# A change to a kernel

A Trainium2 kernel in raw Bass for eight cores. Each change is traced through the code before it is run; then its result is given, and at the end why.

## The inputs

From the reference program:

~~~python
D_MODEL = 1024
BATCH = 8
SEQ = 2048
DEPTH = 1
DEC_BATCH = 128
DEC_SEQ = 1
PAST_LEN = 16384
PAGE_SIZE = 128
D_CONV = D_MODEL
CONV_WIDTH = 31
D_POOL = D_MODEL
POOL_WINDOWS = (2, 4, 8, 16)
POOL_GROUPS = len(POOL_WINDOWS)
POOL_GW = D_POOL // POOL_GROUPS
POOL_MAX = 16
D_FF = ((8 * D_MODEL // 3 + 127) // 128) * 128
N_MOD = 9
D_IN = 2 * D_CONV + D_POOL + 2 * D_MODEL
DN_ALPHA = (2.0 * DEPTH) ** 0.25
DN_BETA = (8.0 * DEPTH) ** -0.25
FFN_RES = 0.5
LN_EPS = 1e-5
kernel_name = "gated_conv_pool_macaron_decoder_step"
def setup_inputs(seed: int = 0) -> dict:
    key = jax.random.key(seed)
    ks = jax.random.split(key, 32)
    f32 = jnp.float32
    def nrm(k, shape, scale):
        return jax.random.normal(k, shape, f32) * scale
    def gain(k, shape):
        return 1.0 + 0.05 * jax.random.normal(k, shape, f32)
    L = DEPTH
    return {
        "x_prompt": nrm(ks[0], (BATCH, SEQ, D_MODEL), 1.0),
        "x_sample": nrm(ks[1], (DEC_BATCH, DEC_SEQ, D_MODEL), 1.0),
        "state_conv": nrm(ks[2], (L, DEC_BATCH, CONV_WIDTH - 1, D_CONV), 0.5),
        "state_pool": nrm(ks[3], (L, DEC_BATCH, POOL_MAX - 1, D_POOL), 1.0),
        "c_prompt": nrm(ks[4], (BATCH, D_MODEL), 1.0),
        "c_sample": nrm(ks[5], (DEC_BATCH, D_MODEL), 1.0),
        "w_ada": nrm(ks[6], (L, D_MODEL, N_MOD * D_MODEL), 0.5 * D_MODEL ** -0.5),
        "b_ada": nrm(ks[7], (L, N_MOD * D_MODEL), 0.01),
        "ffn1_w_in": nrm(ks[8], (L, D_MODEL, 2 * D_FF), D_MODEL ** -0.5),
        "ffn1_w_out": nrm(ks[9], (L, D_FF, D_MODEL), DN_BETA * D_FF ** -0.5),
        "ln1_g": gain(ks[10], (L, D_MODEL)),
        "ln1_b": nrm(ks[11], (L, D_MODEL), 0.02),
        "w_in": nrm(ks[12], (L, D_MODEL, D_IN), D_MODEL ** -0.5),
        "conv_w": nrm(ks[13], (L, CONV_WIDTH, D_CONV), CONV_WIDTH ** -0.5),
        "conv_b": nrm(ks[14], (L, D_CONV), 0.02),
        "conv_ln_g": gain(ks[15], (L, D_CONV)),
        "conv_ln_b": nrm(ks[16], (L, D_CONV), 0.02),
        "w_conv_out": nrm(ks[17], (L, D_CONV, D_MODEL), D_CONV ** -0.5),
        "pool_w": nrm(ks[18], (L, POOL_GROUPS, POOL_GW, POOL_GW), POOL_GW ** -0.5),
        "pool_scale": 1.0 + 0.1 * jax.random.normal(ks[19], (L, D_POOL), f32),
        "w_pool_out": nrm(ks[20], (L, D_POOL, D_MODEL), D_POOL ** -0.5),
        "w_out": nrm(ks[21], (L, D_MODEL, D_MODEL), DN_BETA * D_MODEL ** -0.5),
        "ln2_g": gain(ks[22], (L, D_MODEL)),
        "ln2_b": nrm(ks[23], (L, D_MODEL), 0.02),
        "ffn2_w_in": nrm(ks[24], (L, D_MODEL, 2 * D_FF), D_MODEL ** -0.5),
        "ffn2_w_out": nrm(ks[25], (L, D_FF, D_MODEL), DN_BETA * D_FF ** -0.5),
        "ln3_g": gain(ks[26], (L, D_MODEL)),
        "ln3_b": nrm(ks[27], (L, D_MODEL), 0.02),
    }
~~~

## The kernel

This version passes the check below. Parts that the changes do not touch are left out, as marked.

~~~python
import numpy as np
from contextlib import ExitStack
import concourse.bass as bass
import concourse.mybir as mybir
from concourse.bass_utils import run_bass_kernel_spmd
F32 = mybir.dt.float32
BF16 = mybir.dt.bfloat16
AF = mybir.ActivationFunctionType
ALU = mybir.AluOpType
AX = mybir.AxisListType
D = 1024
KC = 8
DFF = 2816
FC = 22
NP = 1024
SW = 16
# ... lines 17 to 21 left out
SLOT = 4096
NQ = 4
NM = 256
NG = 32
# ... lines 26 to 32 left out
MIXER_RUN = 2048
# ... lines 34 to 39 left out
        self.W = w
        self.NB = nb
        self.tiles = [(c, nb) for c in range(0, w, nb)]
        self.nt = len(self.tiles)
        self.s = w > NP
GA = Grp("a", 1044, 348)
GB = Grp("b", 1024, 512)
# ... lines 47 to 53 left out
    def mark(self, *keys, step=1):
        self.n += step
        for k in keys:
            self.at[k] = self.n
        return self.sem, step
    def wait_ge(self, e, key):
        v = self.known.get(key, 0) if not self.known else self.known[key]
        if self.met.get(id(e), 0) < v:
            self.met[id(e)] = v
            e.wait_ge(self.sem, v)
# ... lines 64 to 66 left out
def emit(tables):
    nc = bass.Bass("TRN2", target_bir_lowering=False)
    def din(name, shape):
        return nc.dram_tensor(name, list(shape), F32, kind="ExternalInput").ap()
    def dout(name, shape):
        return nc.dram_tensor(name, list(shape), F32, kind="ExternalOutput").ap()
    def dscr(name, shape, dt):
        return nc.dram_tensor(name, list(shape), dt, kind="Internal").ap()
# ... lines 75 to 83 left out
    ffn_in_w = [din("ffn1_w_in", [11, 128, SLOT]), din("ffn2_w_in", [11, 128, SLOT])]
    ffn_out_w = [din("ffn1_w_out", [KC, 128, FC * 128]), din("ffn2_w_out", [KC, 128, FC * 128])]
# ... lines 86 to 96 left out
    y_d = {"a": dout("y_a", [KC, 128, NP + SW]), "b": dout("y_b", [KC, 128, NP])}
# ... lines 98 to 108 left out
    with es:
        def sb(name, shape, dt=F32):
            return es.enter_context(nc.sbuf_tensor(name, list(shape), dt))
# ... lines 112 to 124 left out
        h_t = {"a": sb("hA", [128, KC, GA.W], BF16), "b": sb("hB", [128, KC, GB.W], BF16)}
        VB = sb("VB", [128, KC * GA.W])
        VS = sb("VS", [128, NG * (GHAL + NM)], BF16)
        ring = sb("ring", [128, NSLOT, SLOT], BF16)
        scr = [sb("scr0", [128, GA.W]), sb("scr1", [128, GA.W])]
        XS = sb("XS", [128, 3, GA.W])
        mean_sb = sb("mean_sb", [128, GA.W])
        rstd_sb = sb("rstd_sb", [128, GA.W])
        R = sb("R", [128, 22976], BF16)
# ... lines 134 to 136 left out
        gls = sb("gls", [128, KC, SW])
        ups = sb("ups", [128, KC, SW])
        ctx = sb("ctx", [128, KC, SW])
        mpv = sb("mpv", [128, KC, SW])
        csb = sb("csb", [128, KC, SW])
# ... lines 142 to 144 left out
        ps = es.enter_context(nc.psum_tensor("ps", [128, 8, 512], F32))
        def hid(g, j):
            return R[:, j * g.W:(j + 1) * g.W]
# ... lines 148 to 155 left out
        xs_bf = XS[:, :, :].rearrange("p s n -> p (s n)").bitcast(BF16)
        toep = [xs_bf[:, i * 1152:(i + 1) * 1152] for i in range(5)] + [
            poolw[:, :, :, :].rearrange("p a b n -> p (a b n)")[:, 0:1152], cwv[:, :, :].rearrange("p g n -> p (g n)")]
# ... lines 159 to 166 stand in the diff
        hflat = h_t["a"][:, :, :].rearrange("p c n -> p (c n)")
# ... lines 168 to 179 left out
        class Quad:
            def __init__(self, g, hh, tbufs, other, xb, yb, cb):
# ... lines 182 to 185 left out
                H, W = self.H, 2 * self.H
# ... lines 187 to 254 left out
        def paced(st, u):
            if u <= DETOUR:
                return 1 if u < (GB if st == "f2a" else GA).nt else 0
# ... lines 258 to 272 stand in the diff
        signals = {}
        def signal(name):
            if name not in signals:
                signals[name] = Signal(es.enter_context(nc.semaphore(name)), tables.get(name, {}))
            return signals[name]
        P = signal("pe_acc")
        A = signal("act_out")
        V = signal("dve_out")
        def DM(name):
            return signal("d_" + name)
# ... lines 283 to 293 left out
            return sorted(range(5), key=lambda i: max((s - n) % NSLOT for s in ring_slots(i)))
# ... lines 295 to 300 stand in the diff
            return (2 * j + b + 4 * t) % 8
        def load_x(e, t, odd):
            a, z = tile_cols(t)
            for i in range(odd, KC, 2):
                e.dma_start(out=chunk(VB, GA, i)[:, a:z], in_=x_d["a"][i][:, a:z]).then_inc(*DM("s_x%d%d" % (i, t)).mark(0, step=16))
# ... lines 306 to 311 stand in the diff
        class Steps:
            def __init__(self):
                self.gens = []
            def add(self, g):
                self.gens.append(g)
            def step(self, n=1):
                for _ in range(n):
                    while self.gens:
                        try:
                            next(self.gens[0])
                            break
                        except StopIteration:
                            self.gens.pop(0)
            def drain(self):
                while self.gens:
                    self.step()
        def tensor_program(e):
# ... lines 329 to 342 left out
            def ada(i, w=None, direct=None):
                key = ("ada", i)
                if direct is None:
                    wsig(key, 0).wait_ge(e, key)
                    wsig(key, 1).wait_ge(e, key)
                    v = wv(key, KC, 512)
                else:
                    DM("s_a%d" % i).wait_ge(e, key)
                A.wait_ge(e, "cT")
                bk = 6 + i % 2
                take([bk], V, ("mod", i))
                ins = None
                for m in range(4):
                    for k in range(KC):
                        lt = v[:, k] if direct is None else kn(direct[k // 4], 512)[:, k % 4]
                        ins = e.matmul(ps[:, bk, m * 17:(m + 1) * 17], lt[:, m * 128:(m + 1) * 128], cT[:, k, :],
                                       start=(k == 0), stop=(k == KC - 1))
                ins.then_inc(*P.mark(key, ("lo", key), ("hi", key)))
# ... lines 361 to 376 left out
            def early(j, i0, i1):
                key = ("f1a", j // 2)
                v = wv(key, KC, 512)
                for b in range(2):
                    o = b * 256 + (j % 2) * 128
                    if i0 == 0:
                        take_group(b, GA, (A, V)[b], ("keep", j, b))
                    ins = None
                    for k in range(i0, i1):
                        wsig(key, k // 4).wait_ge(e, key)
                        for t in range(GA.nt):
                            hpre_ready(k, t)
                        ins = mmk(bank(b, GA), v[:, k, o:o + 128], hp(k), k, KC)
                    if i1 == KC:
                        ins.then_inc(*P.mark(("early", j, b)))
# ... lines 392 to 395 left out
            def first(j, b, t, k0, k1):
# ... lines 397 to 402 left out
                for k in range(k0, k1):
                    wsig(key, k // 4).wait_ge(e, key)
                    hpre_ready(k, t)
                    ins = mmk([(ps[:, bk, 0:GA.NB], t * GA.NB, GA.NB)], v[:, k, o:o + 128], hp(k), k, KC)
                if k1 == KC:
# ... lines 408 to 414 stand in the diff
                        i = 2 * j + b
# ... lines 416 to 420 left out
                    if j % 2:
                        ins.then_inc(*P.mark(("shift", j // 2), ("lo", key), ("hi", key)))
            def ffn_in(g, st, ln, hook, b0=0):
                hh = h_t[g.name]
                for blk in range(b0, FC // 2):
                    key = (st, blk)
                    v = wv(key, KC, 512)
                    for jj in range(2):
                        j = 2 * blk + jj
                        for b in range(2):
                            take_group(b, g, *((A, ("z", st, j)), (V, ("hid", st, j)))[b])
                            o = b * 256 + jj * 128
                            for k in range(KC):
                                if k % 4 == 0:
                                    wsig(key, k // 4).wait_ge(e, key)
                                if j == 2 * b0 and b == 0:
                                    h_ready(g, ln, k)
                                ins = mmk(bank(b, g), v[:, k, o:o + 128], hh[:, k, :], k, KC)
                                if k == 3 and jj and b:
                                    ins.then_inc(*P.mark(("lo", key)))
                            ins.then_inc(*P.mark(("gu", st, j, b), *([("hi", key)] if jj and b else [])))
                        hook(j)
            def winograd(g, q, st, ln, hook):
# ... lines 444 to 483 left out
                def p6(u):
# ... lines 485 to 608 left out
            def mixer(st, g, ln):
# ... lines 610 to 621 left out
                bg.drain()
# ... lines 623 to 640 left out
                bg.drain()
# ... lines 642 to 646 left out
            def tail(g, st, fin):
                n = TPARTS[2][1]
                c0 = TPARTS[2][0]
# ... lines 650 to 662 left out
                for part, (r0, rn) in enumerate(TPARTS):
                    for oc in range(KC):
                        v = wsl[oc].rearrange("p (k n) -> p k n", n=128)
                        bk = 3 * (oc % 2) + part if part < 2 else TBANK[oc % 3]
                        DM("wt%d" % oc).wait_ge(e, 0)
                        take([bk], V, ("v", st + str(part), oc))
                        for k in range(FC):
                            V.wait_ge(e, ("hid", fin, k))
                            ins = e.matmul(ps[:, bk, 0:rn], v[:, k, :], hid(g, k)[:, r0:r0 + rn],
                                           start=(k == 0), stop=(k == FC - 1))
# ... lines 673 to 680 stand in the diff
                stat(KC - 2)
                stat(KC - 1)
            ada(2)
            for j, b in EPAIRS:
                first(j, b, 0, 0, 4)
            ada(3)
            for j, b in EPAIRS:
                first(j, b, 0, 4, 8)
# ... lines 689 to 700 stand in the diff
                bg.step(paced("f1b", u))
                if u in ADA_F1B:
                    ada(ADA_F1B[u])
            winograd(GB, Q1, "f1b", "0b", hook_f1b)
            bg.drain()
# ... lines 706 to 720 left out
            bg.drain()
# ... lines 722 to 724 left out
            bg.drain()
            tail(GB, "t", "f2b")
        def scalar_program(e):
            bg = Steps()
            def act(out, in_, func, *keys, bias=0.0, scale=1.0):
                e.activation(out=out, in_=in_, func=func, bias=bias, scale=scale).then_inc(*A.mark(*keys))
            def rsqrt(g, name, tiles):
                r0, rn = tiles[0][0], sum(n for _, n in tiles)
# ... lines 733 to 740 left out
            def ln(g, name, bname, mod, tiles, behind, bk=6):
                hh = h_t[g.name]
                r0, rn = tiles[0][0], sum(n for _, n in tiles)
                for sig, key in behind:
                    sig.wait_ge(e, key)
                for i, (c0, n) in enumerate(tiles):
                    P.wait_ge(e, ("st", name, i))
                    act(mean_sb[:, c0:c0 + n], ps[:, bk, 0:n], AF.Copy, ("ms", name, i))
# ... lines 749 to 754 stand in the diff
                yield
                for k in range(KC + 2):
                    c = k - 1
                    if 0 <= c < KC:
                        v = chunk(VB, g, c)[:, r0:r0 + rn]
                        V.wait_ge(e, ("lnv", name, c))
                        act(v, v, AF.Identity, ("lnb", name, c), bias=pv(bname, c))
                        if mod is not None:
                            A.wait_ge(e, ("lnb", name, c))
                            mod_wait(e, (mod, c), (mod + 1, c))
                            act(hh[:, c, 0:NP], v[:, 0:NP], AF.Identity, ("h", name, c), bias=modp(mod, c), scale=modp(mod + 1, c))
                    yield
            def ffn_in(g, st, behind, hook, b0=0):
                for sig, key in behind:
                    sig.wait_ge(e, key)
                for j in range(2 * b0, FC):
                    z = scr[j % 2][:, 0:g.W]
# ... lines 772 to 779 stand in the diff
                log, exp = detour
# ... lines 781 to 819 left out
            def keep(j):
                P.wait_ge(e, ("early", j, 0))
                act(P3(pre[2 * j], GA), pb(0, GA), AF.Copy, ("keep", j, 0))
# ... lines 823 to 828 left out
            def scaled(t, *cs_):
                a, z = tile_cols(t)
                z = min(z, NP)
                for c in cs_:
                    x_ready(e, c, t)
                    mod_wait(e, (1, c))
# ... lines 835 to 845 stand in the diff
                V.wait_ge(e, ("cacc", st))
                act(cms, ps[:, 6, 0:NM], AF.Copy, ("cms", st))
                act(crs, ps[:, 6, 0:NM], AF.Square, ("crs", st))
# ... lines 849 to 859 left out
                for k in range(NG // 2 + 1):
                    u = k - 1
                    if u >= 0:
                        c = u // 2
                        for t in range(2):
                            gi = 2 * u + t
# ... lines 866 to 870 left out
                            act(slst[:, c % 4, gi % 4, :], conv[:, gi, :], AF.Silu, ("cs", st, gi),
                                bias=cpv[:, 2, gi:gi + 1], scale=cpv[:, 1, gi:gi + 1])
# ... lines 873 to 889 left out
            def mixer(st, g, behind, other):
# ... lines 891 to 900 left out
                bg.drain()
                def conv_unit(u):
# ... lines 903 to 914 left out
                    for t in range(2):
                        gi = 2 * u + t
# ... lines 917 to 946 left out
                bg.drain()
# ... lines 948 to 957 left out
            wsig(("ada", 3), 1).wait_ge(e, ("ada", 3))
# ... lines 959 to 962 left out
            keep_first(0)
# ... lines 964 to 976 stand in the diff
                mod_wait(e, (0, c), (1, c))
                act(h_t["b"][:, c, 0:NP], XS[:, c % 2, 0:NP], AF.Identity, ("h", "0b", c), bias=modp(0, c), scale=modp(1, c))
            V.wait_ge(e, ("hid", "f1a", FC - 1))
            for oc in range(KC):
                if oc < 7:
                    square(GA, "o1a", oc)
                if oc == 0:
                    h0b(0)
# ... lines 985 to 991 stand in the diff
                P.wait_ge(e, ("fold", n))
                if n < 8:
                    V.wait_ge(e, ("lnv", "1a", 7))
# ... lines 995 to 997 left out
            V.wait_ge(e, ("hid", "f1b", FC - 1))
# ... lines 999 to 1010 left out
            bg.drain()
            V.wait_ge(e, ("hid", "f2a", FC - 1))
# ... lines 1013 to 1016 left out
            bg.drain()
            V.wait_ge(e, ("hid", "f2b", FC - 1))
            hh = h_t["b"]
            for part, (r0, rn) in enumerate(TPARTS):
                st = "t%d" % part
                for oc in range(KC):
                    v = chunk(VB, GB, oc)[:, r0:r0 + rn]
                    V.wait_ge(e, ("v", st, oc))
                    if part < 2:
                        if oc == 2:
                            V.wait_ge(e, ("ls", st, 1))
                        if oc < 2 and part == 1:
# ... lines 1029 to 1042 stand in the diff
            V.wait_ge(e, "tvar")
            act(rstd_sb[:, c0:c0 + n], rstd_sb[:, c0:c0 + n], AF.Ln, "tln", bias=epsT[:, 1:2])
            A.wait_ge(e, "tln")
            act(rstd_sb[:, c0:c0 + n], rstd_sb[:, c0:c0 + n], AF.Exp, "trstd", scale=-0.5)
            V3 = VB[:, 0:KC * NP].rearrange("p (c n) -> p c n", n=NP)[:, :, c0:c0 + n]
# ... lines 1048 to 1053 stand in the diff
                e.tensor_tensor(out=out, in0=in0, in1=in1, op=op).then_inc(*V.mark(*keys))
            def stt(out, in0, scalar, in1, op0, op1, *keys):
                e.scalar_tensor_tensor(out=out, in0=in0, scalar=scalar, in1=in1, op0=op0, op1=op1).then_inc(*V.mark(*keys))
# ... lines 1057 to 1060 left out
            def cpy(out, in_, *keys):
                e.tensor_copy(out=out, in_=in_).then_inc(*V.mark(*keys))
# ... lines 1063 to 1066 left out
            def ada(i):
                src = ps[:, 6 + i % 2, 0:68].rearrange("p (m t) -> p m t", t=17)
                dst = modT[:, 4 * i:4 * i + 4, :]
                bb = baT[:, 4 * i:4 * i + 4].unsqueeze(2).to_broadcast([128, 4, 17])
                m = i // 2
                DM("s_p").wait_ge(e, 1)
                P.wait_ge(e, ("ada", i))
                if m in (1, 4, 7):
                    stt(dst, src, 1.0, bb, ALU.add, ALU.add, ("mod", i))
                elif m in GATE:
                    V.wait_ge(e, ("ba", m))
                    stt(dst, src, GATE[m], bb, ALU.mult, ALU.add, ("mod", i))
                else:
                    tt(dst, src, bb, ALU.add, ("mod", i))
            def ln(g, name, gname, mod, tiles, st, bk=6, bk2=None):
                hh = h_t[g.name]
                bk2 = bk + 1 if bk2 is None else bk2
                r0, rn = tiles[0][0], sum(n for _, n in tiles)
# ... lines 1085 to 1095 left out
                for k in range(KC + 2):
# ... lines 1097 to 1114 left out
                    yield
            def ffn_in(g, st, hook, b0=0):
                for j in range(2 * b0, FC):
# ... lines 1118 to 1126 stand in the diff
                key = (st, b)
                a11, a12, a21, a22 = wblock(wv(key, KC, 512))
# ... lines 1129 to 1190 left out
            def sums(g, st, name, oc, r0, n):
# ... lines 1192 to 1194 left out
                for i in range(2):
# ... lines 1196 to 1206 left out
                    last = oc == KC - 1
# ... lines 1208 to 1235 left out
            def keep(j):
                P.wait_ge(e, ("early", j, 1))
                cpy(P3(pre[2 * j + 1], GA), pb(1, GA), ("keep", j, 1))
# ... lines 1239 to 1251 left out
            def scaled_samples():
                for c in range(KC):
                    x_ready(e, c, GA.nt - 1)
                    mod_wait(e, (1, c))
# ... lines 1256 to 1270 stand in the diff
                DM("s_w").wait_ge(e, 1)
                if gi >= 7:
                    DM("tw%d" % (gi % 7)).wait_ge(e, gi - 7)
# ... lines 1274 to 1348 left out
            def conv_sums(st, u):
# ... lines 1350 to 1353 left out
                last = u == NG // 2 - 1
# ... lines 1355 to 1412 left out
            def gated(st, g, name):
                for oc in range(KC):
# ... lines 1415 to 1424 left out
                    else:
# ... lines 1426 to 1429 left out
                        if st == "mb" and 3 <= oc <= 6:
                            if oc == 3:
                                P.wait_ge(e, ("ada", 17))
# ... lines 1433 to 1440 left out
            def mixer(st, g, name, xsig):
# ... lines 1442 to 1465 left out
                bg.drain()
# ... lines 1467 to 1484 left out
                bg.drain()
# ... lines 1486 to 1509 left out
            scaled(2, 0, 2, 4, 6)
# ... lines 1511 to 1517 stand in the diff
            A.wait_ge(e, "cT")
            cpy(shb, modT[:, 0:8, :], "shb")
            for c in (0, 2, 3, 5, 7):
                mod_wait(e, (0, c), (1, c))
                x_ready(e, c, 0, 1, 2)
                tsc(h_t["a"][:, c, 0:NP], chunk(VB, GA, c)[:, 0:NP], modp(1, c), modp(0, c), ALU.mult, ALU.add, ("h", "0a", c))
# ... lines 1524 to 1537 stand in the diff
                    build_toep(2 * (j - 6))
                    build_toep(2 * (j - 6) + 1)
                if j >= 15:
# ... lines 1541 to 1547 stand in the diff
                resid(GA, "o1a", "1a", oc, 2, chunk(VB, GA, oc), True)
                if oc in ADA_O1A:
# ... lines 1550 to 1570 left out
            bg.drain()
# ... lines 1572 to 1590 left out
            bg.drain()
# ... lines 1592 to 1605 left out
            bg.drain()
            for part, (r0, rn) in enumerate(TPARTS):
                st = "t%d" % part
                for oc in range(KC):
# ... lines 1610 to 1614 left out
                    resid(GB, st, "3b%d" % part, oc, 8, slots[oc % len(slots)][:, 0:rn], False, r0, rn, ps[:, bk:bk + 1, 0:rn], part < 2)
                    if part == 2 and oc == KC - 1:
# ... lines 1617 to 1627 stand in the diff
            vs = [V3[:, 0:4, :], V3[:, 4:8, :]]
            rs = rstd_sb[:, c0:c0 + n]
# ... lines 1630 to 1643 left out
        def gpsimd_program(e):
# ... lines 1645 to 1649 left out
            def load_half(key, src, n, h):
# ... lines 1651 to 1657 left out
                e.dma_start(out=ring[:, s, a:z], in_=src[:, a:z], max_dma_last_dim=run(key, h)).then_inc(
# ... lines 1659 to 1662 left out
            def load(key, src, n=SLOT):
                reserve(key, n)
                load_half(key, src, n, 0)
                load_half(key, src, n, 1)
            def load_ada(i):
                load(("ada", i), w_ada[i])
            def ffn_in(f, st, hook, b0=0):
                for blk in range(b0, FC // 2):
                    load((st, blk), ffn_in_w[f][blk])
                    hook(2 * blk)
                    hook(2 * blk + 1)
# ... lines 1674 to 1677 left out
            def ada_direct(i):
                for h, home in enumerate(ada_home(i)):
                    e.dma_start(out=home, in_=w_ada[i][:, 2048 * h:2048 * h + 2048], max_dma_last_dim=MIXER_RUN).then_inc(
                        *DM("s_a%d" % i).mark(*([("ada", i)] if h else []), step=16))
            def load_fold(half):
# ... lines 1683 to 1687 left out
                e.dma_start(out=fold_src(half), in_=w_po[half], max_dma_last_dim=8192).then_inc(
                    *DM("s_wp%d" % half).mark(half, step=16))
            def mixer(st):
# ... lines 1691 to 1702 left out
                if st == "ma":
# ... lines 1704 to 1706 left out
                    P.wait_ge(e, ("ada", 11))
# ... lines 1708 to 1710 left out
                    P.wait_ge(e, ("ada", 12))
                    ada_direct(14)
                    P.wait_ge(e, ("ada", 13))
                    ada_direct(15)
                else:
# ... lines 1716 to 1719 left out
                    P.wait_ge(e, ("ada", 16))
# ... lines 1721 to 1730 left out
            load_half(("ada", 3), w_ada[3], SLOT, 1)
            load_half(("f1a", 0), ffn_in_w[0][0], SLOT, 1)
# ... lines 1733 to 1750 stand in the diff
                    load_fold(oc - 3)
            ffn_in(0, "f1b", lambda j: load_ada(ADA_F1B[j]) if j in ADA_F1B else None)
# ... lines 1753 to 1755 left out
            def load_in(st, b):
                load((st, b), ffn_in_w[1][b])
# ... lines 1758 to 1764 stand in the diff
                load_out(oc)
# ... lines 1766 to 1781 left out
        def sync_program(e):
            bg = Steps()
            def ln(g, name, mod, dst, tiles):
                r0, rn = tiles[0][0], sum(n for _, n in tiles)
                for i in range(len(tiles)):
                    yield
                for k in range(KC + 2):
                    c = k - 1
                    if 0 <= c < KC:
                        v = chunk(VB, g, c)[:, r0:r0 + rn]
                        A.wait_ge(e, ("lnb", name, c))
                        if mod is None:
                            nn = min(rn, (NP + SW if g.s else NP) - r0)
                            e.dma_start(out=dst[c][:, r0:r0 + nn], in_=v[:, 0:nn]).then_inc(*DM("yo%d" % c).mark((name, c), step=16))
                        else:
                            if g.s:
                                pass
                            e.dma_start(out=dst[c], in_=v).then_inc(*DM("xo%d" % c).mark((name, c), step=16))
                    yield
            def feed(st, src, name, n, c):
# ... lines 1802 to 1807 left out
                elif st == "ma":
                    P.wait_ge(e, ("ada", 15))
# ... lines 1810 to 1816 left out
                e.dma_start(out=mslot[c % 3] if st == "mb" else XS[:, c % 3, 0:n], in_=src[c]).then_inc(*DM("xi%d" % (c % 3)).mark((st, c), step=16))
            def tload(st, gi):
                if gi >= NG:
                    return
                if gi >= NTOEP:
                    P.wait_ge(e, ("conv", st, (gi - NTOEP) // 2))
                DM("tw%d" % (gi % 7)).wait_ge(e, gi)
                e.dma_start(out=toep[gi % NTOEP], in_=tp_dr[gi]).then_inc(*DM("tl%d" % (gi % NTOEP)).mark((st, gi), step=16))
            def mixer(st, g, prev, x1):
# ... lines 1826 to 1840 left out
                bg.drain()
# ... lines 1842 to 1844 left out
                def siluln(c):
                    d_ = chunk(VS, g, c)[:, 0:NP]
# ... lines 1847 to 1864 left out
            load_x(e, 0, 0)
# ... lines 1866 to 1883 stand in the diff
                if c == 1:
                    for gi in range(NG - 7, NG):
                        DM("tw%d" % (gi % 7)).wait_ge(e, gi)
# ... lines 1887 to 1890 left out
            bg.drain()
# ... lines 1892 to 1911 left out
            e.dma_start(out=gls_d[:, :], in_=gls[:, :, :].rearrange("p c s -> p (c s)")).then_inc(*DM("o_s").mark(0, step=16))
# ... lines 1913 to 1918 left out
            bg.drain()
# ... lines 1920 to 1925 left out
            def feed_tail(part, c):
                slots = YSLOTS[part]
                if c >= KC:
                    return
                r0, rn = TPARTS[part]
                if c >= len(slots):
                    V.wait_ge(e, ("v", "t%d" % part, c - len(slots)))
                else:
                    P.wait_ge(e, ("p", "f2b", 19 if part < 2 else 21, 3))
# ... lines 1935 to 1962 stand in the diff
            block.vector(vector_program)
# ... lines 1964 to 1989 left out
def make_in_maps(x_prompt, x_sample, state_conv, state_pool, c_prompt, c_sample,
# ... lines 1991 to 1999 left out
    V = np.zeros((32, 4, NG, ND, 4), np.float32)
# ... lines 2001 to 2022 left out
    sc, sp = f(state_conv)[0], f(state_pool)[0]
# ... lines 2024 to 2042 left out
def kernel(**inputs):
# ... lines 2044 to 2048 left out
    R = res.results
    yp, ys, ncp, npp, ncs, nps = [], [], [], [], [], []
# ... lines 2051 to 2065 left out
    return (c(np.stack(yp, axis=0)), c(np.concatenate(ys, axis=0)), c(np.stack(ncp, axis=0)[None]),
            c(np.stack(npp, axis=0)[None]), c(np.concatenate(ncs, axis=0)[None]), c(np.concatenate(nps, axis=0)[None]))
~~~

## The check

Each version is built for the chip and then run in the instruction-level simulator with its race detector on. The run must end, and the outputs must be finite and agree with the reference within bounds. A version can fail by a data race, a semaphore race, a deadlock, NaN or inf, wrong values, a read of memory that it has not written, or a refusal by the build. The simulator fills memory that was never written with NaN and refuses most reads of bytes that still belong to an earlier tile.

## Change 1, to the kernel above

~~~diff
--- before.py
+++ after.py
@@ -159,8 +159,9 @@
         XV = VB[:, :].rearrange("p (c n) -> p c n", n=GA.W)
         hpre = R[:, 14616:14616 + 8352].rearrange("p (c n) -> p c n", n=GA.W)
         shb = cin[:, :, :].rearrange("p c t -> p (c t)").bitcast(BF16)[:, 0:KC * 17].rearrange("p (c t) -> p c t", t=17)
-        pre = [XS[:, i, :] for i in range(3)] + [mean_sb[:, :], rstd_sb[:, :]] + [
-            R[:, 8352 + 2088 * i:8352 + 2088 * i + 2088].bitcast(F32) for i in range(3)]
+        rows = lambda i: R[:, i * GA.W:(i + 2) * GA.W].bitcast(F32)
+        pre = [rows(6), XS[:, 0, :], XS[:, 1, :], XS[:, 2, :], mean_sb[:, :], rows(8), rstd_sb[:, :], rows(10), rows(12)] + [
+            h_t["b"][:, :, :].rearrange("p c n -> p (c n)")[:, 2088 * i:2088 * i + 2088].bitcast(F32) for i in range(3)]
         s1, s2 = mean_sb[:, 0:512], rstd_sb[:, 0:512]
         cms, crs = mean_sb[:, 512:512 + NM], rstd_sb[:, 512:512 + NM]
         rflat = ring[:, :, :].rearrange("p s n -> p (s n)")
@@ -258,15 +259,16 @@
             return 2 if u == FC - 1 else 1 - u % 2
         MID_FOLDS = [(), (), (), (2,), (5,), (8,), (11,), (14, 15)]
         FOLDS = [(), (), (0, 1), (3, 4), (6, 7), (9, 10), (12, 13), ()]
-        ADA_F1A = {5: 4, 8: 5, 11: 6}
+        ADA_F1A = {7: 4, 9: 5, 11: 6}
         ADA_O1A = {1: 7, 3: 8}
         ADA_F1B = {4: 9, 8: 10}
+        NE = 6
         EPAIRS = ((0, 0), (0, 1), (1, 0), (1, 1))
         GATE = {2: 0.5 / ALPHA, 5: 0.5 / ALPHA, 8: 0.5 / ALPHA}
         UORD = (6, 0, 4, 2, 7, 1, 5, 3)
         SLAST = {"o1a": "1a", "o1b": "1b", "ma": "2a", "mb": "2b", "o2a": "3a"}
         TPARTS = ((0, 512), (512, 320), (832, 192))
-        TSTEP = (2, 2, 2, 1, 2, 1, 2, 2)
+        TSTEP = {"act": (2, 2, 2, 2, 1, 2, 1, 0), "dve": (3, 1, 2, 1, 2, 1, 1, 0), "sp": (2, 2, 2, 2, 2, 2, 2, 2)}
         TBANK = (2, 5, 0)
         YSLOTS = [[xsl[:, 0:512], xsl[:, 512:1024]], [xsl[:, 1024:1344], xsl[:, 1344:1664]],
                   [xsl[:, 1664 + 192 * i:1856 + 192 * i] for i in range(7)]]
@@ -295,6 +297,12 @@
         n_uses = len(ring_known)
         wsl = [hflat[:, 0:2816], hflat[:, 2816:5632]] + [rflat[:, i * 2816:(i + 1) * 2816] for i in ring_order(n_uses)] + [
             VS[:, 0:2816]]
+        def store_last(e, by, i):
+            c0, n = TPARTS[2]
+            V3 = VB[:, 0:KC * NP].rearrange("p (c n) -> p c n", n=NP)[:, :, c0:c0 + n]
+            by.wait_ge(e, ("ty", 2 * i + 1))
+            e.dma_start(out=y_d["b"][2 * i:2 * i + 2, :, c0:c0 + n].rearrange("c p n -> p c n"),
+                        in_=V3[:, 2 * i:2 * i + 2, :]).then_inc(*DM("yp%d" % i).mark(0, step=16))
         def tile_cols(t):
             return t * GA.NB, (t + 1) * GA.NB
         def ebank(j, b, t):
@@ -306,6 +314,10 @@
         def x_ready(e, c, *ts_):
             for t in ts_:
                 DM("s_x%d%d" % (c, t)).wait_ge(e, 0)
+        def bias_of(i):
+            return mpv[:, i % 8, i // 8:i // 8 + 1]
+        def sample_bias_of(i):
+            return csb[:, i, :] if i < 8 else gls[:, i - 8, :]
         def mod_wait(e, *ms):
             for m, c in ms:
                 V.wait_ge(e, ("mod", (8 * m + c) // 4))
@@ -408,7 +420,7 @@
                     ins.then_inc(*P.mark(("first%d" % t, j, b)))
             def shift_bias():
                 take([6], V, "shift1")
-                for j in range(4):
+                for j in range(NE):
                     key = ("f1a", j // 2)
                     v = wv(key, KC, 512)
                     for b in range(2):
@@ -673,8 +685,10 @@
                         ins.then_inc(*P.mark(("o", st + str(part), oc)))
                         if part == 2 and oc > 1:
                             stat(oc - 2)
-                        bg.step(1 if part < 2 else TSTEP[oc])
-                    if part != 1:
+                        if part == 2 and oc == 0:
+                            bg.drain()
+                        bg.step(1)
+                    if part == 0:
                         bg.drain()
                     if part < 2:
                         bg.add(ln_stats(g, "3b%d" % part, [(r0, rn)], *((1, 4) if part else ())))
@@ -689,12 +703,13 @@
             for t in (1, 2):
                 for j, b in EPAIRS:
                     first(j, b, t, 0, 8)
-            early(2, 0, 8)
+            for j in range(2, NE - 1):
+                early(j, 0, 8)
             ada(0, direct=[VS[:, 0:2048], VS[:, 2048:SLOT]])
             ada(1, direct=[VS[:, SLOT:SLOT + 2048], VS[:, SLOT + 2048:2 * SLOT]])
-            early(3, 0, 8)
+            early(NE - 1, 0, 8)
             shift_bias()
-            ffn_in(GA, "f1a", "0a", lambda j: ada(ADA_F1A[j]) if j in ADA_F1A else None, 2)
+            ffn_in(GA, "f1a", "0a", lambda j: ada(ADA_F1A[j]) if j in ADA_F1A else None, NE // 2)
             ffn_out(GA, "o1a", "f1a", lambda oc: ada(ADA_O1A[oc]) if oc in ADA_O1A else None)
             bg.add(ln_stats(GA, "1a", GA.tiles))
             def hook_f1b(u):
@@ -749,6 +764,8 @@
                     act(rstd_sb[:, c0:c0 + n], ps[:, bk, 0:n], AF.Square, ("ms2", name, i))
                     if i < len(tiles) - 1:
                         yield
+                if name == "3b1":
+                    yield
                 if name not in ("1a", "2b", "3a"):
                     for part in rsqrt(g, name, tiles):
                         part()
@@ -772,8 +789,8 @@
                     P.wait_ge(e, ("gu", st, j, 0))
                     if j >= 2 * b0 + 2:
                         V.wait_ge(e, ("hid", st, j - 2))
-                    if st == "f1a" and 6 <= j < 10:
-                        V.wait_ge(e, ("fe", j - 6))
+                    if st == "f1a" and NE + 1 <= j <= 2 * NE:
+                        V.wait_ge(e, ("fe", j - NE - 1))
                     act(P3(z, g), pb(0, g), AF.Silu, ("z", st, j))
                     hook(j)
             def winograd(q, st, ln, hook, detour, g0, prev):
@@ -835,11 +852,12 @@
                     act(hp(c)[:, a:z], chunk(VB, GA, c)[:, a:z], AF.Identity, ("hpre%d" % t, c), scale=modp(1, c))
             def finish_early(j):
                 a = pre[2 * j]
-                z = scr[j % 2]
+                z = scr[(j + NE - 1) % 2]
                 V.wait_ge(e, ("feb", 2 * j))
-                V.wait_ge(e, ("hid", "f1a", j + 4))
+                if j > 0:
+                    V.wait_ge(e, ("hid", "f1a", j + NE - 1))
                 A.wait_ge(e, ("keep", j, 0))
-                act(z[:, 0:NP], a[:, 0:NP], AF.Silu, ("fez0", j), bias=mpv[:, 2 * j, 0:1])
+                act(z[:, 0:NP], a[:, 0:NP], AF.Silu, ("fez0", j), bias=bias_of(2 * j))
                 act(z[:, NP:GA.W], a[:, NP:GA.W], AF.Silu, ("fez", j))
             def conv_ln(st, g):
                 P.wait_ge(e, ("cst", st))
@@ -964,13 +982,15 @@
             scaled(2, 1, 3, 5, 7)
             keep_first(1)
             keep_first(2)
-            keep(2)
+            for j in range(2, NE - 1):
+                keep(j)
             for c in (1, 4, 6):
                 x_ready(e, c, 0, 1, 2)
                 mod_wait(e, (0, c), (1, c))
                 act(h_t["a"][:, c, 0:NP], chunk(VB, GA, c)[:, 0:NP], AF.Identity, ("h", "0a", c), bias=modp(0, c), scale=modp(1, c))
-            keep(3)
-            ffn_in(GA, "f1a", [], lambda j: finish_early(j - 4) if j < 8 else None, 2)
+            keep(NE - 1)
+            finish_early(0)
+            ffn_in(GA, "f1a", [], lambda j: finish_early(j + 1 - NE) if j < 2 * NE - 1 else None, NE // 2)
             def h0b(c):
                 V.wait_ge(e, ("scs", KC - 1))
                 DM("xi%d" % (c % 2)).wait_ge(e, ("0b", c))
@@ -985,7 +1005,7 @@
                     h0b(1)
                 elif oc < 7:
                     h0b(oc + 1)
-            bg.add(ln(GA, "1a", "ln1_b", 3, GA.tiles, [(V, ("fe", 3)), (A, ("fez", 2))]))
+            bg.add(ln(GA, "1a", "ln1_b", 3, GA.tiles, [(V, ("fe", NE - 1)), (A, ("fez", NE - 1))]))
             winograd(Q1, "f1b", "1a", lambda u: bg.step(paced("f1b", u)), rsqrt(GA, "1a", GA.tiles), GA, "o1a")
             bg.drain()
             def fold_step(n):
@@ -1029,14 +1049,21 @@
                             V.wait_ge(e, ("sum", "3b0"))
                         act(scr[oc % 2][:, r0:r0 + rn], v, AF.Square, ("sq", st, oc))
                     else:
+                        if oc == 0:
+                            next(middle)
                         act(hh[:, oc, r0:r0 + rn], v, AF.Copy, ("tcp", oc))
                         if oc < KC - 1:
                             act(tsqv[:, oc, :], v, AF.Square, ("tsq", oc))
-                    bg.step(1 if part < 2 else TSTEP[oc])
+                        if oc == 0:
+                            next(middle)
+                            bg.add(middle)
+                    bg.step(1 if part < 2 else TSTEP["act"][oc])
                 if part != 1:
                     bg.drain()
-                if part < 2:
-                    bg.add(ln(GB, "3b%d" % part, "ln3_b", None, [(r0, rn)], [(V, ("lnv", "3a", 7))], *((1,) if part else ())))
+                if part == 0:
+                    bg.add(ln(GB, "3b0", "ln3_b", None, [(r0, rn)], [(V, ("lnv", "3a", 7))]))
+                elif part == 1:
+                    middle = ln(GB, "3b1", "ln3_b", None, [(r0, rn)], [(V, ("lnv", "3a", 7))], 1)
             c0, n = TPARTS[2]
             P.wait_ge(e, ("tsm", KC - 1))
             act(rstd_sb[:, c0:c0 + n], ps[:, 3, 0:n], AF.Square, "tms2")
@@ -1048,6 +1075,7 @@
             V.wait_ge(e, ("tmul", 0))
             for c in range(4):
                 act(V3[:, c, :], V3[:, c, :], AF.Identity, ("ty", c), bias=pv("ln3_b", c), scale=pv("ln3_g", c))
+            store_last(e, A, 1)
         def vector_program(e):
             bg = Steps()
             def tt(out, in0, in1, op, *keys):
@@ -1118,9 +1146,9 @@
                     z = scr[j % 2][:, 0:g.W]
                     P.wait_ge(e, ("gu", st, j, 1))
                     A.wait_ge(e, ("z", st, j))
-                    if st == "f1a" and 8 <= j < 14:
-                        V.wait_ge(e, ("fe", 3))
-                        A.wait_ge(e, ("fez", 3))
+                    if st == "f1a" and NE <= j < 14:
+                        V.wait_ge(e, ("fe", min(j - NE, NE - 1)))
+                        A.wait_ge(e, ("fez", min(j - NE, NE - 1)))
                     tt(P3(hid(g, j), g), pb(1, g), P3(z, g), ALU.mult, ("hid", st, j))
                     hook(j)
             def weight_sum(st, b, *which):
@@ -1256,15 +1284,15 @@
                 tt(hpre[:, :, NP:NP + SW], XV[:, :, NP:NP + SW], modT[:, 8:16, 1:17], ALU.mult, "hpres")
             def finish_early(j):
                 a, b = pre[2 * j], pre[2 * j + 1]
-                z = scr[j % 2]
+                z = scr[(j + NE - 1) % 2]
                 V.wait_ge(e, "shift1")
                 A.wait_ge(e, ("keep", j, 0))
                 V.wait_ge(e, ("keep", j, 1))
-                tt(a[:, NP:NP + SW], a[:, NP:NP + SW], csb[:, 2 * j, :], ALU.add, ("feb", 2 * j))
-                tt(b[:, NP:NP + SW], b[:, NP:NP + SW], csb[:, 2 * j + 1, :], ALU.add, ("feb", 2 * j + 1))
+                tt(a[:, NP:NP + SW], a[:, NP:NP + SW], sample_bias_of(2 * j), ALU.add, ("feb", 2 * j))
+                tt(b[:, NP:NP + SW], b[:, NP:NP + SW], sample_bias_of(2 * j + 1), ALU.add, ("feb", 2 * j + 1))
                 A.wait_ge(e, ("fez", j))
                 V.wait_ge(e, ("feb", 2 * j + 1))
-                stt(hid(GA, j)[:, 0:NP], b[:, 0:NP], mpv[:, 2 * j + 1, 0:1], z[:, 0:NP], ALU.add, ALU.mult, ("fe0", j))
+                stt(hid(GA, j)[:, 0:NP], b[:, 0:NP], bias_of(2 * j + 1), z[:, 0:NP], ALU.add, ALU.mult, ("fe0", j))
                 tt(hid(GA, j)[:, NP:GA.W], b[:, NP:GA.W], z[:, NP:GA.W], ALU.mult, ("fe", j), ("hid", "f1a", j))
             def build_toep(gi):
                 o = tst[:, gi % 7, :]
@@ -1511,7 +1539,8 @@
             scaled_samples()
             keep_first(1)
             keep_first(2)
-            keep(2)
+            for j in range(2, NE - 1):
+                keep(j)
             ada(0)
             ada(1)
             mod_wait(e, (0, 0), (0, 4))
@@ -1524,14 +1553,17 @@
             tt(ctx[:, :, :], XV[:, :, NP:NP + SW], modT[:, 8:16, 1:17], ALU.mult, ("hst", "0a"))
             V.wait_ge(e, ("hst", "0a"))
             tt(h_t["a"][:, :, NP:NP + SW], ctx[:, :, :], modT[:, 0:8, 1:17], ALU.add, ("hs", "0a", 7))
-            P.wait_ge(e, ("shift", 1))
-            p6 = ps[:, 6, 0:136].rearrange("p (i t) -> p i t", t=17)
-            cpy(csb[:, :, :], p6[:, :, 1:17], "shift0")
-            cpy(mpv[:, :, 0:1], p6[:, :, 0:1], "shift1")
-            keep(3)
+            P.wait_ge(e, ("shift", NE // 2 - 1))
+            p6 = ps[:, 6, 0:34 * NE].rearrange("p (i t) -> p i t", t=17)
+            cpy(csb[:, :, :], p6[:, 0:8, 1:17], "shift0")
+            cpy(gls[:, 0:2 * NE - 8, :], p6[:, 8:2 * NE, 1:17], "shift0")
+            cpy(mpv[:, :, 0:1], p6[:, 0:8, 0:1], "shift0")
+            cpy(mpv[:, 0:2 * NE - 8, 1:2], p6[:, 8:2 * NE, 0:1], "shift1")
+            keep(NE - 1)
+            finish_early(0)
             def hook_f1a(j):
-                if j < 8:
-                    finish_early(j - 4)
+                if j < 2 * NE - 1:
+                    finish_early(j + 1 - NE)
                 if j in ADA_F1A:
                     ada(ADA_F1A[j])
                 if j >= 6:
@@ -1541,7 +1573,7 @@
                     sample_conv_state(j - 15)
                 if j == FC - 1:
                     sample_conv_state(KC - 1)
-            ffn_in(GA, "f1a", hook_f1a, 2)
+            ffn_in(GA, "f1a", hook_f1a, NE // 2)
             for oc in range(KC):
                 A.wait_ge(e, ("h", "0a", 6))
                 V.wait_ge(e, ("hst", "0a"))
@@ -1617,11 +1649,16 @@
                         v = chunk(VB, GB, oc)[:, r0:r0 + rn]
                         V.wait_ge(e, ("v", st, oc))
                         tt(tsqv[:, oc, :], v, v, ALU.mult, ("tsq", oc))
-                    bg.step(1 if part < 2 else TSTEP[oc])
+                    bg.step(1 if part < 2 else TSTEP["dve"][oc])
+                    if part == 2 and oc == 0:
+                        next(middle)
+                        bg.add(middle)
                 if part != 1:
                     bg.drain()
-                if part < 2:
-                    bg.add(ln(GB, "3b%d" % part, "ln3_g", None, [(r0, rn)], st, *((1, 4) if part else ())))
+                if part == 0:
+                    bg.add(ln(GB, "3b0", "ln3_g", None, [(r0, rn)], st))
+                elif part == 1:
+                    middle = ln(GB, "3b1", "ln3_g", None, [(r0, rn)], st, 1, 4)
             c0, n = TPARTS[2]
             V3 = VB[:, 0:KC * NP].rearrange("p (c n) -> p c n", n=NP)[:, :, c0:c0 + n]
             b4 = lambda a: a.unsqueeze(1).to_broadcast([128, 4, n])
@@ -1733,18 +1770,19 @@
             for c in range(KC):
                 x_ready(e, c, 1)
             load(("f1a", 1), ffn_in_w[0][1])
+            load(("f1a", 2), ffn_in_w[0][2])
             for i in range(2):
                 e.dma_start(out=VS[:, i * SLOT:(i + 1) * SLOT], in_=w_ada[i], max_dma_last_dim=8192).then_inc(
                     *DM("s_a%d" % i).mark(("ada", i), step=16))
             def hook_f1a(j):
-                if j == 4:
+                if j == NE:
                     e.dma_start(out=mask[:, :, :], in_=mask_d.rearrange("p (c q) -> p c q", q=4)).then_inc(*DM("s_w").mark(0, step=16))
                     e.dma_start(out=cwv[:, :, :], in_=cwv_d.rearrange("p (g n) -> p g n", n=36)).then_inc(*DM("s_w").mark(1, step=16))
                 if j in ADA_F1A:
                     load_ada(ADA_F1A[j])
                 if j == 20:
                     e.dma_start(out=bones[:, :], in_=bo_d[:, :]).then_inc(*DM("s_v").mark(0, step=16))
-            ffn_in(0, "f1a", hook_f1a, 2)
+            ffn_in(0, "f1a", hook_f1a, NE // 2)
             ffn_out(0, "o1a", lambda oc: load_ada(ADA_O1A[oc]) if oc in ADA_O1A else None)
             def hook_o1b(oc):
                 if oc in (3, 4):
@@ -1758,7 +1796,7 @@
             def load_out(oc):
                 load(("o2a", oc), ffn_out_w[1][oc], FC * 128)
             def tail_weights(oc):
-                e.dma_start(out=wsl[oc], in_=ffn_out_w[1][oc], max_dma_last_dim=8192).then_inc(*DM("wt%d" % oc).mark(0, step=16))
+                e.dma_start(out=wsl[oc], in_=ffn_out_w[1][oc], max_dma_last_dim=MIXER_RUN).then_inc(*DM("wt%d" % oc).mark(0, step=16))
             for b in range(FC // 2):
                 load_in("f2a", b)
             for oc in range(KC):
@@ -1866,18 +1904,21 @@
             wsig(("ada", 3), 1).wait_ge(e, ("ada", 3))
             load_x(e, 1, 0)
             load_x(e, 2, 0)
+            DM("s_a1").wait_ge(e, ("ada", 1))
             e.dma_start(out=cws[:, :, :], in_=cws_d.rearrange("p (c k) -> p c k", k=31)).then_inc(*DM("s_k").mark(0, step=16))
             e.dma_start(out=cpv[:, :, :], in_=cpv_d.rearrange("p (r g) -> p r g", g=NG)).then_inc(*DM("s_k").mark(1, step=16))
             e.dma_start(out=invc[:, :, :, :], in_=invc_d.rearrange("p (g q m) -> p g q m", g=4, q=4)).then_inc(*DM("s_k").mark(2, step=16))
             for gi in range(NG):
                 V.wait_ge(e, ("toep", gi))
-                if gi == 1:
+                if gi == 10:
+                    V.wait_ge(e, ("fe", NE - 1))
+                    A.wait_ge(e, ("fez", NE - 1))
                     e.dma_start(out=sx480, in_=sconvT.rearrange("c p n -> p c n")).then_inc(*DM("sx480").mark(0, step=16))
                 e.dma_start(out=tp_dr[gi], in_=tst[:, gi % 7, :]).then_inc(*DM("tw%d" % (gi % 7)).mark(gi, step=16))
             for c in range(KC):
                 if c < 2:
-                    V.wait_ge(e, ("fe", 2))
-                    A.wait_ge(e, ("fez", 2))
+                    V.wait_ge(e, ("fe", NE - 1))
+                    A.wait_ge(e, ("fez", NE - 1))
                 else:
                     A.wait_ge(e, ("h", "0b", c - 2))
                 e.dma_start(out=XS[:, c % 2, 0:GB.W], in_=x_d["b"][c]).then_inc(*DM("xi%d" % (c % 2)).mark(("0b", c), step=16))
@@ -1935,28 +1976,29 @@
                 DM("xo%d" % c).wait_ge(e, ("2b", c))
                 e.dma_start(out=slots[c % len(slots)][:, 0:rn], in_=xr_d["b", 2][c][:, r0:r0 + rn]).then_inc(
                     *DM("xt%d%d" % (part, c % len(slots))).mark(c, step=16))
-            for part in range(3):
-                if part == 2:
-                    bg.drain()
+            for part in range(2):
                 for c in range(len(YSLOTS[part])):
                     feed_tail(part, c)
+            bg.drain()
+            def all_landed(last):
+                for name, s in list(signals.items()):
+                    if name.startswith("d_") and name.startswith(("d_xt", "d_yo", "d_yp")) == last:
+                        s.wait_ge(e, "all")
             for part, (r0, rn) in enumerate(TPARTS):
                 for oc in range(KC):
                     feed_tail(part, oc + len(YSLOTS[part]))
-                    bg.step(1 if part < 2 else TSTEP[oc])
+                    if part == 0 and oc < len(YSLOTS[2]):
+                        feed_tail(2, oc)
+                    bg.step(1 if part < 2 else TSTEP["sp"][oc])
                 if part != 1:
                     bg.drain()
                 if part < 2:
                     bg.add(ln(GB, "3b%d" % part, None, y_d["b"], [(r0, rn)]))
-            c0, n = TPARTS[2]
-            V3 = VB[:, 0:KC * NP].rearrange("p (c n) -> p c n", n=NP)[:, :, c0:c0 + n]
-            for i in (0, 2, 1, 3):
-                (V if i > 1 else A).wait_ge(e, ("ty", 2 * i + 1))
-                e.dma_start(out=y_d["b"][2 * i:2 * i + 2, :, c0:c0 + n].rearrange("c p n -> p c n"),
-                            in_=V3[:, 2 * i:2 * i + 2, :]).then_inc(*DM("yp%d" % i).mark(0, step=16))
-            for name, s in list(signals.items()):
-                if name.startswith("d_"):
-                    s.wait_ge(e, "all")
+                if part == 1:
+                    all_landed(False)
+            for i in (0, 2, 3):
+                store_last(e, V if i > 1 else A, i)
+            all_landed(True)
         with nc.Block() as block:
             block.tensor(tensor_program)
             block.scalar(scalar_program)
~~~

### Trace

1. The hunks in order.
- `pre` grows from 8 to 12 views: rows of R, XS 0..2, mean_sb, rstd_sb, and three views over hB.
- `ADA_F1A` moves to {7, 9, 11}; `NE = 6` is new; `TSTEP` becomes a table per engine.
- `store_last`, `bias_of` and `sample_bias_of` are new. The last two read mpv column i//8 and csb or gls.
- `shift_bias` covers j 0..5, so 12 biases of 17 columns in bank 6.
- The PE tail drains `bg` at part 2, oc 0, and no longer after part 1.
- `early` runs for j = 2..5, and f1a starts at block 3.
- ACT: an extra yield for "3b1", `fe` waits for j 7..12, scr parity (j+5)%2, `finish_early(0)` ahead of the loop, and `middle` stepped by hand.
- DVE: `fe` waits for j 6..13, copies of biases into csb, gls and mpv, and `middle`.
- GpSimd: ("f1a", 2) loaded early, the mask at j = 6, `MIXER_RUN` in `tail_weights`.
- SP: a wait on s_a1, sx480 moved to gi 10, XS loads behind fe 5, feeds reordered, `all_landed` twice.

2. Sizes of `pre`. GA.W is 1044, and `rows(i)` takes 2088 bf16, which is 1044 fp32. rows(6) = R[6264:8352], rows(8) = R[8352:10440], rows(10) = [10440:12528], rows(12) = [12528:14616]. hpre starts at 14616, so rows(12) ends exactly there. The hB views end at 6264 of 8·1024 = 8192. The list has 1+3+1+1+1+1+1 = 9 entries plus 3, which is 12 = 2·NE. Every element offset is even, so the bitcast is 4-byte aligned.

3. Does a hidden row overwrite a kept row too soon? hid(j) occupies row j. By index, pre[0] = rows 6,7; pre[1..4] = XS0, XS1, XS2, mean; pre[5] = rows 8,9; pre[6] = rstd; pre[7] = rows 10,11; pre[8] = rows 12,13; pre[9..11] = hB. DVE's hid(6) and hid(7) need pre[0], read by ACT in finish_early(0): at j = 6 it waits fe 0 and fez 0. hid(7) waits fe 1. Rows 8,9 hold pre[5], the b of early 2; hid(8) waits fe 2. Rows 10,11 hold pre[7], the b of early 3; hid(10) waits fe 4, and hid(9) waits fe 3. Rows 12,13 hold pre[8], the a of early 4; hid(12) waits min(6,5) = 5. Each reader is covered by the printed waits.

4. Is the order ACT↔DVE free of a cycle? DVE emits finish_early(0) before the loop; then hid(6), hook finish_early(1), hid(7), finish_early(2), up to j = 10 giving 5. ACT emits finish_early(0), z(6), finish_early(1), z(7), and so on. ACT's finish_early(j) for j > 0 waits hid j+5, so finish_early(1) waits hid(6). DVE's hid(6) needs z(6), which precedes. scr: finish_early(0) uses scr[5%2] = scr1, and z(6) uses scr0. finish_early(1) uses scr0, after hid(6) was read. z(7) uses scr1: its wait is for j from NE+1 = 7 to 12 on fe j−7, so fe 0. z(8) uses scr0 after fe 1 and hid(6). z(12) waits fe 5. Last: finish_early(5) uses scr[10%2] = scr0 after hid(10); z(12) uses scr0. All close.

5. Does scr1 hold anything older at finish_early(0)? The earlier writes that would use scr stand in no printed line before f1a; the previous version used scr0 after hid(4). The first z of f1a used scr0 unguarded already, and scr1 was used next by z(5), guarded only by its own pair. No printed conflict.

6. PSUM and biases. 12·17 = 204 fp32 columns fit bank 6. `key = ("f1a", j//2)` reaches block 2, and the wait becomes ("shift", 2), which the PE marks at odd j = 5. The P count also covers the earlier two. gls and mpv: `gls[:, 0:4, :]` and `mpv[:, 0:4, 1:2]` take 4 rows each, and `bias_of(11)` is mpv[:, 3, 1:2]. DVE waits "shift1", its own later mark, which covers all four copies because marks on V count in order. ACT waits ("feb", 2j), later on the same counter. The repeated "shift0" key keeps the last value, and nothing printed reads it.

7. Ring. Block 2 is loaded before s_a, and PE `early(2..4)` use blocks 1, 1, 2 before ada(0). The ring must now keep three f1a blocks live until `shift_bias`, which marks lo/hi of blocks 0..2 at odd j. `reserve` is left out. After block 2 come block 3 (hook at 6 and 7) and ada at 7. GpSimd issues loads in f1a order 3, mask, ada 4, 4, ada 5; PE consumes the ada in hook j = 7, after block 3 (j = 6,7), then block 4. The order agrees. In `mmk`-based `early`, wsig waits match the loads' halves.

8. Bank takes. `early` takes `take_group(b, GA, (A,V)[b], ("keep", j, b))`, meaning the group's release. `early(5)` comes after ada(0) and ada(1). ACT runs keep(2), (3), (4), then h0a, keep(5); DVE runs keep 2..4, ada 0, ada 1, bias copies, keep(5). PE's shift_bias follows early(5), which needs keep 4 only. DVE's keep(5) waits for early 5 and comes after shift. No cycle.

9. Bank 6 afterwards. `take([6], V, "shift1")` names the releaser; the last copy carries "shift1". ada(4) (bank 6) comes later and waits there.

10. hB as `pre[9..11]`. hB's first writer in this phase is h0b(0), in the o1a loop on ACT, after `V.wait_ge(("hid","f1a",21))`, which is later than fe 5 on V; ACT's own read ended before fe 5. Is hB also home to something during f1a? Other prior users, such as sample state, sit in left-out lines. XS: SP's sx480 moved behind fe 5, and the 0b loads too, so XS readers are closed. Toeplitz slots in XS come later. What of gls? `sample_bias_of` reads it; its later writers are in left-out lines of the mixer.

11. mean_sb and rstd_sb now hold early 2 and 3; ln "1a" waits ("fe", 5), ("fez", 5). This closes. DVE `sums` on o1a come after hid. `conv` state via `sample_conv_state` starts at j ≥ 15, where csb is free; sx480's location is unprinted, and its load at gi 10 precedes. build_toep(10) is emitted in hook j = 11, after finish_early(5) at j = 10, so SP's wait is satisfiable. sx480 lands before j = 15's reader only through its own wait, which is unprinted but semaphore based.

12. Does SP's queue stall? tst has 7 slots: build_toep(gi) waits tw of gi−7. At gi = 10 SP waits for fe 5; in j = 10 DVE emits finish_early(5) first, and build_toep up to 2·(10−6)+1 = 9 after it. DVE's build_toep(9) waits tw of 2. No cycle. The mask load at j = 6 (GpSimd) sits before load_ada(4); build_toep(0) at j = 6 waits s_w. GpSimd hook(6) comes after load block 3, which needs only a ring slot. Closed.

13. The tail. PE part 2, oc 0 drains ln_stats "3b1" into banks 1 and 4. ACT's part 2, oc 0: next(middle) before tcp 0, next after, then add, with the extra yield for "3b1" between ms2 and rsqrt. With one tile, the first next ends at the new yield, after the Square of bank 1; the second runs rsqrt and reaches the old yield; it then needs DVE's variance. DVE runs next(middle) after tsq(0)/sum. DVE's part-2 oc 0 waits for PE o and SP's xt, and in next(middle) for PE's st and ACT's ms2, which ACT emits before tcp 0. Part-2 PE banks are TBANK (2, 5, 0), apart from 1 and 4.

14. Step counts. The ln body has KC+2 = 10 further yields; ACT gives 2+2+2+2+1+2+1+0 = 12, then drains. DVE gives 11, then drains. SP's ln gives 1+10 yields over 16 steps. ACT `lnb c` waits lnv c; DVE at oc 0 does 3 plus one next. DVE's ln of "3b1" must not wait on an ACT item sitting behind an ACT wait for DVE's later tsq. DVE's first step waits ms2 and its next one rstd, both emitted by ACT in oc 0. ACT's lnb at oc k needs lnv a few units ahead: DVE by oc 1 has about 4 nexts plus, and ACT by oc 1 has 3. ACT's ("v", t2, oc+1) wait needs DVE's resid of oc+1, issued after DVE's bg at oc. DVE resid waits only PE and xt. So any ACT wait meets earlier DVE work unless DVE waits on later ACT work; the middle lines are unprinted.

15. feed_tail(2, c) now issues in part 0 at oc 0..6, after feed_tail(0, oc+2). It waits for ("p","f2b",21,3), satisfied by f2b's end. Slot addresses 1664.. are disjoint from parts 0 and 1. `bg.drain()` on SP before part 0 finishes "3a". `feed_tail(1, oc+2)` in part 1 needs v t1, and later part 2 c = 7 waits v t2 0. No SP wait points forward.

16. `all_landed(False)`: startswith(tuple) == False selects d_ signals other than xt, yo, yp. "all" is their final count; those signals must get no later marks. It runs after part 1's ln is added, before part 2, and wt comes from GpSimd. Do wt7 loads depend on anything behind SP? wsl needs ring, hA and VS only; no later SP act feeds them. ACT's `store_last(e, A, 1)` issues from ACT after ty 3, and SP's final `all_landed(True)` waits yp1. Signals must exist when SP is emitted: `signals` is a shared dict and block order puts scalar before sync. `known` makes "all" usable.

17. In `store_last` on ACT, `A.wait_ge(e, ("ty", 3))` waits for its own completion, then the DMA reads c 2,3. ACT may issue HWDGE by the Trainium skill's DMA page. `mark` on yp1 occurs once.

18. Weighing. The riskiest new access is the write of hid rows 6..13 over kept views, closed by `V.wait_ge(e, ("fe", min(j - NE, NE - 1)))` with its fez partner. Everything printed is ordered; ring reservation and prior users of hB and gls stand in unprinted lines. The forecast is a pass, with the residual risk in a race there.

Verdict before the run: it passes the check (chance of passing: 70 in 100).

### Result

The version passed the check. It also gave the right result on a Trainium2 chip.

## Why change 1 passed

A near version failed with a data race:

~~~text
RaceCondition: Single-core race (core 0)
READ(hB) without proper synchronization with prior op WRITE(hB) that updates d_sx480 to 16, but this READ only waited on d_sx480 >= 0. The prior op is SDMA packets on HWDGE queue of SP (qSPDynamicHW) engines 0,1,2,3,4,5,6,7,8,9,10,11,12,13,14,15 (#19 on engine 0).
Prior Instruction I-15705 :  SP DMACopy out=[dt.float32@hB_set:[[4096, 128], [480, 8], [1, 480]]] in=[dt.float32@sconvT_set:[[480, 128], [61440, 8], [1, 480]]] queue=qSPDynamicHW mode=Copy oob_is_err=True cce_op=AluOpType.bypass single_packet=False ant_dge_precooked=True  update:S[d_sx480]+=16
[cut]
~~~

From that version to this one:

~~~diff
--- before.py
+++ after.py
@@ -1911,5 +1911,7 @@
             for gi in range(NG):
                 V.wait_ge(e, ("toep", gi))
-                if gi == 1:
+                if gi == 10:
+                    V.wait_ge(e, ("fe", NE - 1))
+                    A.wait_ge(e, ("fez", NE - 1))
                     e.dma_start(out=sx480, in_=sconvT.rearrange("c p n -> p c n")).then_inc(*DM("sx480").mark(0, step=16))
                 e.dma_start(out=tp_dr[gi], in_=tst[:, gi % 7, :]).then_inc(*DM("tw%d" % (gi % 7)).mark(gi, step=16))
~~~

The change keeps three early rows in hB: the last three `pre` views are `h_t["b"]` elements 0 to 6263 (3 × 2088 bf16). They are `pre[9]` (b of early 4), `pre[10]` and `pre[11]` (a and b of early 5). The near version's message places `sx480` there too: `hB_set:[[4096, 128], [480, 8], [1, 480]]`, 8 × 480 = 3840 float32, or 7680 bf16 per partition, with no offset printed. The two homes overlap.

The near version issued that DMA at `gi == 1`, after `("toep", 1)`. DVE builds that entry in the hook of j = 6, whereas `finish_early(5)` runs at j = 10. SP could therefore overwrite kept rows not yet read. The message shows a READ of hB that waited on `d_sx480 >= 0` only. The reader is cut. The kernel before the change issued `sx480` at `gi == 1` too and passed, and the only reads of hB that the change adds there are those of `pre[9]` to `pre[11]`, in `finish_early(4)` and `finish_early(5)`.

Here `gi == 10` with `V.wait_ge(e, ("fe", NE - 1))` and `A.wait_ge(e, ("fez", NE - 1))` puts the DMA after the last reads on both engines. `("toep", 10)` is itself built at j = 11, after `finish_early(5)`. SP has passed entries 0 to 9 by then, so nothing waits in a circle. In the kernel before the change no `pre` view lay in hB.

The rule comes from the message and the code: a DMA that writes new contents into a buffer must be ordered after the compute engines' last reads of the old contents, here by a wait.

The trace in hindsight. The forecast was right, but hB was closed for a wrong reason. Step 12 traced SP's wait for `fe` 5, but only to rule out a stall.

Step 1 says that the PE tail drains `bg` "no longer after part 1". The old `if part != 1:` never drained there; the drain that the change drops is the one after part 2.

Step 10 says "hB's first writer in this phase is h0b(0)"; the `sx480` DMA writes hB earlier. Its "XS: SP's sx480" is false as well: the message places it in hB. Step 13 says "DVE runs next(middle) after tsq(0)/sum"; ACT writes tsq 0, and DVE squares only at `oc == KC - 1`. Step 14 says "DVE by oc 1 has about 4 nexts"; `middle` joins `bg` after the three steps of oc 0, so it has at most two.

Steps 5, 7, 11 and 14 rest partly on left-out lines. The pass reports no fault in ring reservation or the tail.

To carry over. When a change parks long-lived rows in a borrowed buffer, list every writer of that buffer, DMA loads under another view's name included, and check that each waits for the last reader of the rows on every engine.
